# A change to a kernel

A Trainium2 kernel in Tile. Each change is traced through the code before it is run; then its result is given, and at the end why.

## The inputs

From the reference program:

~~~python
D_MODEL = 1024
BATCH = 1
SEQ = 1024
DEPTH = 1
GRID_W = 64
CTX_LEN = 256
S5_WIDTH = 512
S5_GROUP_CH = 16
S5_GROUPS = S5_WIDTH // S5_GROUP_CH
S5_STATE = 64
DT_MIN = 1e-3
DT_MAX = 1e-1
CONV_WIDTH = 512
CONV_K = 3
N_EXPERT_GROUPS = 4
EXPERTS_PER_GROUP = 8
N_EXPERTS = N_EXPERT_GROUPS * EXPERTS_PER_GROUP
EXPERT_FF = 512
TOP_K_IN_GROUP = 2
EXPERT_BLOCK = 128
IN_PROJ_WIDTH = S5_WIDTH + 3 * CONV_WIDTH + 2 * D_MODEL
ALPHA = (2.0 * DEPTH) ** 0.25
BETA = (8.0 * DEPTH) ** -0.25
LN_EPS = 1e-6
POS_BASE = 10000.0
kernel_name = 'hybrid_s5_shortconv_hmoe_prefix_block'
~~~

The reference program's inputs, by name, type and shape:

~~~text
x: float32 [1, 1024, 1024]
c: float32 [1, 1024]
ctx: float32 [1, 256, 1024]
c_ctx: float32 [1024]
w_ada: float32 [1, 1024, 6144]
b_ada: float32 [1, 6144]
w_in: float32 [1, 1024, 4096]
s5_log_dt_f: float32 [1, 32]
s5_a_re_f: float32 [1, 32, 64]
s5_a_im_f: float32 [1, 32, 64]
s5_b_re_f: float32 [1, 32, 64, 16]
s5_b_im_f: float32 [1, 32, 64, 16]
s5_c_re_f: float32 [1, 32, 16, 64]
s5_c_im_f: float32 [1, 32, 16, 64]
s5_log_dt_b: float32 [1, 32]
s5_a_re_b: float32 [1, 32, 64]
s5_a_im_b: float32 [1, 32, 64]
s5_b_re_b: float32 [1, 32, 64, 16]
s5_b_im_b: float32 [1, 32, 64, 16]
s5_c_re_b: float32 [1, 32, 16, 64]
s5_c_im_b: float32 [1, 32, 16, 64]
s5_d: float32 [1, 32, 16]
s5_w_glu_val: float32 [1, 512, 1024]
s5_w_glu_gate: float32 [1, 512, 1024]
conv_w: float32 [1, 3, 512]
conv_w_out: float32 [1, 512, 1024]
w_o: float32 [1, 1024, 1024]
ln1_g: float32 [1, 1024]
ln1_b: float32 [1, 1024]
router_w_group: float32 [1, 1024, 4]
router_b_group: float32 [1, 4]
router_w_expert: float32 [1, 1024, 32]
router_b_expert: float32 [1, 32]
exp_w_gate: float32 [1, 32, 1024, 512]
exp_w_up: float32 [1, 32, 1024, 512]
exp_w_down: float32 [1, 32, 512, 1024]
ln2_g: float32 [1, 1024]
ln2_b: float32 [1, 1024]
~~~

## The kernel

This version passes the check below. Parts that the changes do not touch are left out, as marked.

~~~python
import math
from itertools import count
from contextlib import ExitStack
import concourse.bass as bass
import concourse.tile as tile
from concourse import mybir
from concourse.masks import make_identity
from concourse._compat import with_exitstack
F32 = mybir.dt.float32
F32R = mybir.dt.float32r
BF16 = mybir.dt.bfloat16
I32 = mybir.dt.int32
# ... lines 13 to 17 left out
P = 128
T = 1024
D = 1024
NT = T // P
NK = D // P
NE = 32
FF = 512
NPAIR = 16
CH = 8
NJ = T // CH
NJC = 32
ALPHA = 2.0 ** 0.25
EPS = 1e-6
SLOTS = 128
NB = 8
# ... lines 33 to 43 left out
def block_kernel(ctx: ExitStack, tc: tile.TileContext, I, out):
    nc = tc.nc
    V, S, G, PE = nc.vector, nc.scalar, nc.gpsimd, nc.tensor
    def pool(stack, name, bufs=1, **kw):
        return stack.enter_context(tc.tile_pool(name=name, bufs=bufs, reuse_waits="tile", **kw))
    const = pool(ctx, "const")
    scratch = pool(ctx, "scratch", space=DRAM)
    ld = nc.sync.dma_start
    def dram(name, shape, dtype=F32):
        return scratch.tile(shape, dtype, tag=name, name=name)
    def sb(pl, name, shape, dtype=F32, **kw):
        return pl.tile(shape, dtype, tag=kw.pop("tag", name), name=name, **kw)
    xs_d = dram("xs_d", [NT, P, D])
    x1_d = dram("x1_d", [NT, P, D])
    h2_d = dram("h2_d", [T, D])
    y_d = dram("y_d", [2 * T, D])
# ... lines 60 to 65 left out
    ident = sb(const, "ident", [P, P])
# ... lines 67 to 69 left out
    neghalf = sb(const, "neghalf", [P, 1])
# ... lines 71 to 76 left out
    def split(hi, lo, src, eng=None):
        S.activation(hi, src, AF.Copy)
        (eng or V).tensor_tensor(lo, src, hi.bitcast(F32), op=ALU.subtract)
    def mm3(ps, a, b, first, last):
        PE.matmul(ps, a[0], b[0], start=first, stop=False)
        PE.matmul(ps, a[0], b[1], start=False, stop=False)
        PE.matmul(ps, a[1], b[0], start=False, stop=last)
    def ln_stats(pl, src):
        st = sb(pl, "st", [P, 2, 6])
        V.bn_stats(st[:, 0, :], src[:, 0:512])
        V.bn_stats(st[:, 1, :], src[:, 512:1024])
        mv = sb(pl, "mv", [P, 2])
        V.bn_aggr(mv, st)
        ve = sb(pl, "ve", [P, 1])
        V.tensor_scalar(ve, mv[:, 1:2], EPS, None, op0=ALU.add)
        rs = sb(pl, "rs", [P, 1])
        G.tensor_tensor(rs, ve, neghalf, op=ALU.pow)
        return mv[:, 0:1], rs
# ... lines 95 to 118 left out
        are, aim = sa[:, 0:2, :], sa[:, 2:4, :]
# ... lines 120 to 149 left out
        V.tensor_scalar(kk, th, INV2PI, MAGIC, op0=ALU.mult, op1=ALU.add)
        yield
        V.tensor_scalar(kk, kk, MAGIC, None, op0=ALU.subtract)
# ... lines 153 to 156 left out
        V.tensor_scalar(th, th, 0.5, None, op0=ALU.mult)
# ... lines 158 to 170 left out
        V.scalar_tensor_tensor(t1, sn, 1.0, th, op0=ALU.add, op1=ALU.mult)
        yield
        V.tensor_scalar(cs, cs, 1.0, None, op0=ALU.add)
        yield
        V.scalar_tensor_tensor(sn, t1, 2.0, cs, op0=ALU.mult, op1=ALU.mult)
# ... lines 176 to 292 left out
    def ada_sum(d):
        for v in range(2):
            PE.matmul(mt_ps[:, 2 * GN + d, v:v + 1], ACC[d][:, v], ones, start=True, stop=True)
    ACC = []
    PP = {}
    def pos_pe(x):
        if x < len(SEQ) and type(SEQ[x]) is int:
            PP[x] = sb(ps1, "pp", [P, 512])
            PE.matmul(PP[x], sel[:, SEQ[x], :], cemb, start=True, stop=True)
    def pos_pool(x):
        if x < len(SEQ) and type(SEQ[x]) is int:
            G.tensor_tensor(XT[x][:, 0:512], XT[x][:, 0:512], posr, op=ALU.add)
    def ln_a(x):
# ... lines 306 to 311 left out
        MR[x] = ln_stats(lp, xt)
    def ln_n(x):
        if x < len(SEQ):
            XN[x] = sb(lp, "xn", [P, D], bufs=3)
            V.tensor_scalar(XN[x], XT.pop(x), *MR.pop(x), op0=ALU.subtract, op1=ALU.mult)
    TM = {}
    def ln_t(x):
# ... lines 319 to 322 left out
        which = 0 if type(k) is int else 1
        for q in range(2):
            pt = sb(ps1, "tp", [P, 4, P], bufs=3)
            for z in range(4):
                PE.transpose(pt[:, z, :], xn[:, (4 * q + z) * P:(4 * q + z + 1) * P], ident)
            TM[x, q] = sb(lp, "tm", [P, 4, P], bufs=3)
            for z in range(4):
                c = 4 * q + z
                S.activation(TM[x, q][:, z, :], pt[:, z, :], AF.Identity,
                             scale=modT[:, 8 + c, which:which + 1], bias=modT[:, c, which:which + 1])
    def ln_h(x, q, eng):
# ... lines 334 to 336 left out
        off = k * P if type(k) is int else CO + k[1] * P
# ... lines 338 to 340 left out
        eng.tensor_tensor(b, tm, a.bitcast(F32), op=ALU.subtract)
# ... lines 342 to 345 left out
    def gemm_x(i):
# ... lines 347 to 349 left out
        S.activation(uj[:, :, i, :], pu.rearrange("p (g c) -> p g c", c=16), AF.Copy)
    UT, UC = {}, {}
    def ctx_gemm(m):
        pu = sb(ps1, "pu", [P, 512], bufs=2)
        for k in range(NK):
            mm3(pu[:, 0:256], (wuh[:, k, m * P:(m + 1) * P], wul[:, k, m * P:(m + 1) * P]),
                (hh[:, k, CO:T], hl[:, k, CO:T]), k == 0, k == NK - 1)
        UT[m] = sb(lp, "ut", [P, 256])
        S.activation(UT[m], pu[:, 0:256], AF.Copy)
    def ctx_t1(m):
        UC[m] = sb(ep, "ucj", [NJC, 8, CH, 16], bufs=2)
        for q in range(2):
            pt = sb(ps1, "tp", [P, 4, P], bufs=3)
            for z in range(4):
                s_ = 4 * q + z
                PE.transpose(pt[0:NJC, z, :], UT[m][:, s_ * NJC:(s_ + 1) * NJC], ident)
            V.tensor_copy(UC[m][:, :, 4 * q:4 * q + 4, :].rearrange("p g s c -> p s g c"),
                          pt[0:NJC].rearrange("p s (g c) -> p s g c", c=16))
    def ctx_t2(m):
        pt = sb(ps1, "tp", [P, 512], bufs=3)
        for z in range(8):
            PE.transpose(pt[:, z * NJC:(z + 1) * NJC], UC[m][:, z].rearrange("p s c -> p (s c)"), ident[0:NJC, 0:NJC])
# ... lines 372 to 378 left out
    def load_unit(i):
        if i < len(UNITS):
            UW[i] = sb(rawq, "raw", [P, NK, P])
            ld(UW[i], I["w_r"][COL[UNITS[i][0]] + UNITS[i][1]])
# ... lines 383 to 386 left out
    CO = T - 2 * P
# ... lines 388 to 391 left out
    def weave2(*gens):
        live = list(gens)
        while live:
            for g in list(live):
                if next(g, live) is live:
                    live.remove(g)
    load_g(0)
    ld(sa, I["s5_a"])
    load_d(0)
    load_g(1)
    ld(bT, I["b_adaT"])
    ld(posr, I["posr"])
    ld(cemb, I["cemb"])
    ld(sel, I["sel"])
# ... lines 406 to 416 left out
    ld(sbm, I["s5_b"])
    load_x(2)
    def take(g, n):
        for _ in range(n):
            if next(g, MARK) is MARK:
# ... lines 422 to 444 left out
    bTb = bT.unsqueeze(2).to_broadcast([P, 16, 2])
# ... lines 446 to 449 left out
    hp = pool(ph1, "hT", side="right")
    hh = sb(hp, "hh", [P, NK, T], F32R)
    hl = sb(hp, "hl", [P, NK, T], F32R)
# ... lines 453 to 468 left out
    for x, k in enumerate(SEQ):
# ... lines 470 to 473 left out
        if type(k) is int:
# ... lines 475 to 484 left out
        for _ in take(small, 1 if x < 7 else 18 if x == 7 else 3):
            pass
        if k == 6:
            se.close()
            gp = ExitStack()
            rawq = pool(gp, "rawq", 4, side="right")
            wq = pool(gp, "wq", 2, side="right")
# ... lines 492 to 495 left out
    sgp = pool(gp, "sgp", 3, side="right")
    acp = pool(gp, "acp", 1, side="right")
# ... lines 498 to 511 left out
    def post(i, n, pg):
        kind, m = UNITS[i]
        c = slice(n * 512, (n + 1) * 512)
        if kind == "m":
            sg = sb(sgp, "sg", [P, 512])
            S.activation(sg, pg, AF.Sigmoid)
            later(sig_d[m, :, c], sg)
        elif kind == "z":
            if n == 0:
                CV[m] = [sb(*((cvp, "z"), (cvp, "z"), (s5c, "uch"), (s5c, "ucl"))[m], [P, T])]
            S.activation(CV[m][0][:, c], pg, AF.Copy)
        elif kind == "c":
            v = CV[m][0]
            V.tensor_mul(v[:, c], pg, v[:, c])
            if n:
                ac = sb(acp, "ac", [P, T])
                CV[m].append(ac)
                w0, w1, w2 = (cw[:, q, m:m + 1] for q in range(3))
                S.activation(ac, v, AF.Copy, scale=w1)
                L = T - P
                def edge(t_, t0):
                    return t_[:, t0 * P:(t0 + 1) * P].rearrange("p (r j) -> p r j", j=8)
                a0, a7, v0, v7 = edge(ac, 0), edge(ac, 7), edge(v, 0), edge(v, 7)
                for o, a, b in ((ac[:, P:T], v[:, 0:L], w0), (ac[:, 0:L], v[:, P:T], w2),
# ... lines 536 to 543 left out
    def later(dst, src):
        DF.append((dst, src))
# ... lines 546 to 549 left out
    def half(before=(), after=()):
# ... lines 551 to 557 left out
        for f in before:
            next(f, None)
        pg = half_mm(i, n)
        post(i, n, pg)
        for f in after:
            next(f, None)
# ... lines 564 to 567 left out
    ld(scm, I["s5_c"])
    dm = sb(sp, "dm", [32, NPAIR])
    ld(dm, I["s5_d"])
    eye = sb(sp, "eye", [32, 16])
    ld(eye, I["eye"])
    ncim = sb(sp, "ncim", [P, 2, NPAIR, 16])
    QN = 4
    full = [P, QN, CH, 16]
# ... lines 576 to 579 left out
    def cmul(eng, n, q, tab, d, lo, a, b, c_, d_, op_re, op_im):
        sl = slice(QN * q, QN * q + QN)
        def pw(r):
            return tab[:, d, r, sl, lo:lo + CH].unsqueeze(3).to_broadcast(full)
        def mt(ap):
            return ap[:, sl].unsqueeze(2).to_broadcast(full)
        re, im = (sb(sp, f"c{n}{z}", full, bufs=2 - n) for z in "ri")
        x, y = (sb(sp, f"c{n}{z}", full) for z in "xy")
# ... lines 588 to 594 left out
    def prep_v(q, d):
        tab, lo = (pd, 1) if d == 0 else (pa, 0)
        br, bi = bb[:, 0, d], bb[:, 1, d]
        vv = cmul(V, 0, q, tab, d, lo, br, bi, bi, br, ALU.subtract, ALU.add)
        yield
        svh, svl = sb(sp, "svh", [P, 8, 2, 64], F32R), sb(sp, "svl", [P, 8, 2, 64], F32R)
        for r in range(2):
            pt = sb(pst, "t", [P, 4, P])
            for z in range(4):
                PE.transpose(pt[:, z, :], vv[r][:, z].rearrange("p a b -> p (a b)"), ident)
            split(svh[:, :, r], svl[:, :, r], pt.rearrange("p z (g n) -> p (z g) n", g=2))
        for n, s_ in enumerate((svh, svl)):
            later(w_d[q][n, :, :, d * P:(d + 1) * P].rearrange("g s n -> s g n"),
                  s_.bitcast(F32).rearrange("p g r n -> p g (r n)"))
    def prep_r(q):
        kk = sb(sk, "kk", [32, QN, 17, 16])
        sl = slice(QN * q, QN * q + QN)
# ... lines 612 to 615 left out
        V.tensor_tensor(dd, dm[:, sl].unsqueeze(2).to_broadcast([32, QN, 16]),
                        eye.unsqueeze(1).to_broadcast([32, QN, 16]), op=ALU.mult)
        rr = []
        for d in range(2):
            tab, lo = (pa, 1) if d == 0 else (pd, 0)
            cr, ci, ni = scm[:, d], scm[:, 2 + d], ncim[:, d]
            rr.append(cmul(G if d else V, d, q, tab, d, lo, cr, ci, ni, cr, ALU.subtract, ALU.subtract))
        yield
        for d in range(2):
            if d == 0:
                k0 = sb(pst, "t", [P, 512])[0:32, 0:QN * 16].rearrange("p (a b) -> p a b", a=QN)
                for z in range(QN):
                    for n, (d_, r) in enumerate(((0, 0), (0, 1), (1, 0), (1, 1))):
                        PE.matmul(k0[:, z, :], bpd[d_][:, r, z, :], (scm[:, d_] if r == 0 else ncim[:, d_])[:, QN * q + z, :],
# ... lines 630 to 632 left out
            for z in range(4):
                for r in range(2):
                    PE.matmul(pk[0:32, z, :], bpd[d][:, r, z, :],
                              rr[d][r][:, z].rearrange("p a b -> p (a b)"), start=(r == 0), stop=(r == 1))
            dst = kk[:, :, 9:17, :] if d == 0 else kk[:, :, 0:8, :]
            S.activation(dst, pk[0:32].rearrange("p a (t c) -> p a t c", t=CH), AF.Copy)
            rh, rl = (sb(sk, f"r{x}", [P, QN, 2, P], F32R) for x in "hl")
            for r in range(2):
                split(rh[:, :, r], rl[:, :, r], rr[d][r].rearrange("p q a b -> p q (a b)"), G if r else V)
            for n, s_ in enumerate((rh, rl)):
# ... lines 643 to 647 left out
        for n, s_ in enumerate((kh, kl)):
# ... lines 649 to 655 left out
    def ada_to(raw, pl):
        AR["raw"], AR["pl"] = raw, pl
    BR = {}
    def ada_rest(q):
        w = sb(*AR["raw"], [P, NK, P])
        ld(w, I["w_ada"][16 + q])
        yield
        if q % 2 == 0:
            BR[0] = sb(AR["pl"], "br", [1, 2 * P])
            ld(BR[0], I["b_ada"][0:1, 2048 + q * P:2048 + (q + 2) * P])
# ... lines 666 to 674 left out
        PE.matmul(pb[0:1, 0:P], ones, acc, start=True, stop=True)
        c = slice((q % 2) * P, (q % 2 + 1) * P)
# ... lines 677 to 681 left out
    def ada_start():
        g_ = next(aq, None)
        if g_ is not None:
            AQ.append(g_)
            next(g_)
    def ada_slot(more):
        if AC:
            next(AC.pop(0), None)
        if AQ:
            AC.append(AQ.pop(0))
            next(AC[0])
        if more:
            ada_start()
    AC = []
    ada_to((rawq, "raw"), acp)
    HP = 20
    before, after = [[] for _ in range(HP + 8)], [[] for _ in range(HP + 8)]
    for q in range(4):
        v0, v1, r = prep_v(q, 0), prep_v(q, 1), prep_r(q)
        b = 4 * q
        before[b].append(v0)
        before[b + 1].append(v1)
        after[b + 1].append(v0)
        before[b + 2].append(r)
        after[b + 2].append(v1)
        after[b + 3].append(r)
        after[b + 4].append(r)
        before[b + 6 if q < 3 else b + 5].append(r)
        if q < 3:
            after[b + 8].append(prep_m(q))
# ... lines 712 to 730 left out
    def in_a(pr, pt):
        for h in range(2):
            g = 2 * pr + h
            PE.transpose(pt[:, h * P:(h + 1) * P], uj[:, g].rearrange("p s c -> p (s c)"), ident)
# ... lines 735 to 737 left out
    def in_b(pr):
# ... lines 739 to 744 left out
        for h in range(2):
            pv = sb(pst, "t", [P, 512])
            mm3(pv[:, 0:384], (uh[:, h, :], ul[:, h, :]), (wh[:, h, :], wl[:, h, :]), True, True)
            pvs.append(pv)
# ... lines 749 to 752 left out
        for h in range(2):
            S.activation(vj[:, :, h, :], pvs[h][:, 0:256].rearrange("p (a b) -> p a b", a=4), AF.Copy)
# ... lines 755 to 757 left out
    def in_c(pr, pt):
# ... lines 759 to 761 left out
        for dr in range(4):
            PE.transpose(pv[:, dr, :], vj[:, dr].rearrange("p a b -> p (a b)"), ident)
        for dr in range(4):
            PE.transpose(pc[:, dr, :], vjc[:, dr].rearrange("p a b -> p (a b)"), ident[0:NJC, 0:NJC])
        for d in range(2):
            for src, dst, n in ((pv, vs, NJ), (pc, vc, NJC)):
                s_ = src[:, 2 * d:2 * d + 2, :]
                o_ = dst[:, 1:n + 1, :].rearrange("p j (d r q) -> p d r q j", d=2, r=2)[:, d, :, pr, :]
                if n == NJ:
                    S.activation(o_, s_ if d == 0 else s_[:, :, ::-1], AF.Copy)
                else:
                    V.tensor_copy(o_, s_ if d == 0 else s_[:, :, ::-1])
    def scan_step(buf, i):
        cur, new = (buf[:, i + x, :].rearrange("p (d r q) -> p d r q", d=2, r=2) for x in range(2))
        t = [sb(s5w, f"sa{d}", [P, 2, 2, NPAIR], bufs=2) for d in range(2)]
        for d in range(2):
            V.tensor_tensor(t[d], cur[:, d].unsqueeze(2).to_broadcast([P, 2, 2, NPAIR]), kc[:, d], op=ALU.mult)
# ... lines 779 to 784 left out
    for j in range(-2, NPAIR):
        if j == 0:
            next(prep_m(3))
# ... lines 788 to 810 left out
    def steps(n):
        for _ in range(n):
            next(sc_, None)
# ... lines 814 to 826 left out
    def ro_w(pr):
        if pr < NPAIR:
            for h in range(2):
                s_ = slice(64 * h, 64 * h + 64)
# ... lines 831 to 841 left out
    def ro_b(pr):
        r = rpad[pr % 2]
        sh_, sl_ = RS.pop(pr)
        py = sb(pst, "t", [P, 512])[:, 0:256]
        for dr in range(4):
            mm3(py, (sh_[:, dr, :], sl_[:, dr, :]), (r[:, 0, dr, :], r[:, 1, dr, :]), dr == 0, dr == 3)
        yv = uj[:, 2 * pr:2 * pr + 2].rearrange("p g s c -> p (g s c)")
        V.tensor_add(yv, yv, py)
        ro_w(pr + 2)
        if pr % 4 == 3:
            m = pr // 4
            S.activation(ys[:, m].rearrange("p t (g c) -> p t g c", c=16),
# ... lines 854 to 857 left out
    for pr in range(2):
        next(ro_a(pr))
    for j in range(12):
        flush()
        if j:
            next(ro_a(j + 1))
        if j % 2 == 0:
            half()
        next(ro_b(j))
# ... lines 867 to 873 left out
    gt = pool(gts, "gt", 2, side="right")
    ph4 = ExitStack()
    ga = pool(ph4, "ga", 3, side="right")
    yp = pool(ph4, "ya", side="right")
    yh, yl = sb(yp, "yh", [P, 4, T], F32R), sb(yp, "yl", [P, 4, T], F32R)
    gw = pool(ph4, "gw", 2, side="right")
    vp = pool(ph4, "va", side="right")
    vh, vl = sb(vp, "vh", [P, 4, T], F32R), sb(vp, "vl", [P, 4, T], F32R)
    gw2 = pool(ph4, "gw2", 2, side="right")
    pgs = ExitStack()
    psA = pool(pgs, "psA", 2, space=PSUM)
    def ya_t(m):
        for q in range(2):
            pt = sb(pst, "t", [P, 4, P])
            for z in range(4):
                PE.transpose(pt[:, z, :], ys[:, m, 4 * q + z, :], ident)
# ... lines 890 to 892 left out
    def glu_load(m, xs=(1, 2, 0)):
        for x in xs if m < NK else ():
            GR[m, x] = sb(ga, "gr", [P, 4, P])
            ld(GR[m, x], I[WN[x]][m])
# ... lines 897 to 903 left out
    def vb_split(i, eng):
        m, c = i // 2, slice((i % 2) * 512, (i % 2 + 1) * 512)
        split(vh[:, m, c], vl[:, m, c], GR.pop(("v", i)), eng)
    def sig_load(m, n):
        if m < NK:
            SG[m, n] = sb(gt, "sga", [P, 512]), sb(gt, "sgb", [P, 512])
            for t_, r in zip(SG[m, n], (m, 8 + m)):
                ld(t_, sig_d[r, :, n * 512:(n + 1) * 512])
    def glu_mm(m, n, x, ks=range(4)):
# ... lines 913 to 916 left out
        c = slice(n * 512, (n + 1) * 512)
        for k in ks:
            mm3(PS[m, n, x], (a[:, k, :], b[:, k, :]), (rh[:, k, c], rl[:, k, c]), k == 0, k == 3)
    def glu_post(m, n):
# ... lines 921 to 923 left out
        S.activation(sgm, pg, AF.Sigmoid)
        G.tensor_tensor(sgm, sgm, sga, op=ALU.mult)
# ... lines 926 to 932 left out
    next(ro_a(13))
    ya_t(0)
    next(ro_b(12))
    next(ro_a(14))
# ... lines 937 to 939 left out
    next(ro_b(13))
    next(ro_a(15))
# ... lines 942 to 946 left out
    next(ro_b(14))
    next(ro_b(15))
# ... lines 949 to 960 left out
    vb_load(7)
    vb_split(5, G)
    glu_load(0, (0,))
    vb_split(6, V)
    vb_split(7, G)
    for n in range(2):
        glu_mm(0, n, 2)
    glu_split(0, (0,), V)
    for n in range(2):
        sig_load(0, n)
    glu_load(1)
    ro.close()
    mid.close()
    late = pool(ctx, "late")
    g2 = sb(late, "g2b", [P, D])
    tbf = sb(late, "tbf", [P, 2, NE, 3])
    tbi = sb(late, "tbi", [P, 2, NE, 3], I32)
# ... lines 978 to 983 stand in the diff
    iota = sb(late, "iota", [P, 2 * P])
    iotab = sb(late, "iotab", [P, 2 * P], BF16)
    bigp = pool(ctx, "big", NT)
    MG = [sb(bigp, "raw", [P, 2, NK, P], F32R) for _ in range(NT)]
    ld(g2, mod_d[0].partition_broadcast(P))
    gxs = ExitStack()
    gx = pool(gxs, "gx", 2, side="right")
    ada_to((gx, "aw"), gx)
    for m in range(NK):
        glu_split(m + 1)
        glu_load(m + 2)
        if m == 7:
            for n in range(2):
                glu_mm(m, n, 0)
        for n in range(2):
            for x in range(3):
                if (m, n, x) not in PS:
# ... lines 1001 to 1011 left out
    xgs = [sb(gpool, "xg0", [P, D])]
    hip, lop = pool(ctx, "hi", NK), pool(ctx, "lo", NK)
    ph5 = ExitStack()
    o2 = pool(ph5, "o2", 2, side="right")
    op = pool(ph5, "wo", side="right")
    q1 = pool(ph5, "rq", side="right")
    def granule(dtype=F32R, x=0):
        a, b = (hip, lop) if x < NK else (hi2, lo2)
        return sb(a, "hi", [P, D], dtype), sb(b, "lo", [P, D], dtype)
    OW, WO = [], []
    for i in range(NK):
        OW.append(sb(lop, "lo", [P, D]) if i < 4 else sb(o2, ("tt", "x1")[i % 2], [P, D]))
        ld(OW[i], I["w_o"][i])
        if i == 3:
            flush()
    def wo_make(i, e1, e2):
        e1.tensor_tensor(OW[i], OW[i], g2, op=ALU.mult)
        WO.append(granule())
# ... lines 1030 to 1037 left out
        wo_make(i, G if i in (3, 6) else V, G if i == 4 else V)
    lg = sb(q1, "lg", [P, NT, 36])
    NX = 3
    G.memset(xgs[0], 0.0)
# ... lines 1042 to 1048 left out
    ld(l1g, I["ln1_g"].partition_broadcast(P))
    ld(l1b, I["ln1_b"].partition_broadcast(P))
    bc = {}
    for n, nm in ((1, "sh2"), (2, "sc2")):
        bc[nm] = sb(op, nm, [P, D])
        ld(bc[nm], mod_d[n].partition_broadcast(P))
    V.tensor_scalar(bc["sc2"], bc["sc2"], 1.0, None, op0=ALU.add)
    rw = sb(op, "rw", [P, NK, 36])
    ld(rw, I["w_rt"])
    rb = sb(op, "rb", [P, 36])
    ld(rb, I["b_rt"].partition_broadcast(P))
    ii = sb(o2, "ht", [P, NK, P], bufs=1)[:, 0:2].rearrange("p a b -> p (a b)").bitcast(I32)
    G.iota(ii, [[1, 2 * P]], base=0, channel_multiplier=0)
    V.tensor_copy(iota, ii)
    V.tensor_copy(iotab, ii)
    i128 = sb(q1, "i128", [P, 8])
    V.tensor_scalar(i128, iota[:, 0:8], -BIG, None, op0=ALU.add)
    io8 = iota[:, 0:8]
    pid = sb(q1, "pid", [P, 1], I32)
    G.iota(pid, [[0, 1]], base=0, channel_multiplier=1)
# ... lines 1069 to 1071 left out
    V.tensor_scalar(lt, iota[:, 0:P], pidf, None, op0=ALU.is_gt)
    onb = sb(q1, "onb", [P, P], BF16)
    V.memset(onb, 1.0)
    mb = sb(q1, "mb", [P, NT, NE], BF16)
    V.tensor_scalar(vals[:, :, :, 0].rearrange("p a b -> p (a b)"), pidf.to_broadcast([P, 2 * NT]), 1.0, None, op0=ALU.add)
    V.tensor_copy(vals[:, :, :, 1], iota[:, 0:NT].unsqueeze(2).to_broadcast([P, NT, 2]))
    V.tensor_copy(vals[:, :, :, 2], iota[:, 0:2].unsqueeze(1).to_broadcast([P, NT, 2]))
    def pick(pl, i, eng=V):
        rr = sb(pl, "rr", [P, 2, 6, NE], BF16, bufs=3)
        return rr, eng.tensor_tensor(rr, k2[:, i].unsqueeze(2).to_broadcast([P, 2, 6, NE]),
                                   vals[:, i].unsqueeze(3).to_broadcast([P, 2, 6, NE]), op=ALU.mult)
    def place(pl, i, b0, rr, ps, hold=None):
        oa = sb(pl, "oa", [P, 2, 2 * P], BF16, bufs=3)
        if b0:
            yield V.scalar_tensor_tensor(oa, iota.unsqueeze(1).to_broadcast([P, 2, 2 * P]), float(SLOTS * b0),
                                         rank[:, i].unsqueeze(2).to_broadcast([P, 2, 2 * P]), op0=ALU.add, op1=ALU.is_equal)
        else:
            for x in range(2):
                yield V.tensor_scalar(oa[:, x], iotab, rank[:, i, x:x + 1], None, op0=ALU.is_equal)
        if hold is not None:
            hold.append((i, oa, rr))
        else:
            place_pe(i, oa, rr, ps)
    def place_pe(i, oa, rr, ps):
        for x in range(2):
            for b in range(2):
                PE.matmul(ps[b], oa[:, x, b * P:(b + 1) * P], rr[:, x].rearrange("p f e -> p (f e)"),
                          start=(i == 0 and x == 0 and b == 0), stop=(i == NT - 1 and x == 1 and b == 1))
    def decode(pl, ps, out, ints):
        us = []
        for b in range(2):
            v = ps[b].rearrange("p (f e) -> p f e", f=6)
            u = sb(pl, f"u{b}", [P, 6, NE], bufs=1) if pl else sb(gt, "sgm", [P, 6, NE])
            us.append(u)
            V.tensor_copy(u[:, 0:2], v[:, 0:2])
            V.scalar_tensor_tensor(u[:, 0], u[:, 1], float(P), u[:, 0], op0=ALU.mult, op1=ALU.add)
            for dst in (out, ints)[::-1] if ints is not None else (out,):
                V.tensor_scalar(dst[:, b, :, 0], u[:, 0], -1.0, None, op0=ALU.add)
            yield
        for b, u in enumerate(us):
            V.tensor_copy(u[:, 2:6], ps[b].rearrange("p (f e) -> p f e", f=6)[:, 2:6])
            V.scalar_tensor_tensor(u[:, 2], u[:, 2], float(T), u[:, 0], op0=ALU.mult, op1=ALU.add)
            for dst in (out, ints) if ints is not None else (out,):
                V.tensor_scalar(dst[:, b, :, 1], u[:, 2], -1.0, None, op0=ALU.add)
            V.tensor_tensor(u[:, 3], u[:, 3], u[:, 4], op=ALU.add)
            V.tensor_tensor(out[:, b, :, 2], u[:, 3], u[:, 5], op=ALU.add)
# ... lines 1118 to 1121 left out
    def route(i0, n):
        def t(name, *w):
            return sb(q1, name, [P, 4] + list(w))[:, 0:n]
        def bro(ap, w):
            return ap.to_broadcast([P, n, w])
        def first_max(src, w, mx, oh):
            io = i128[:, 0:w].unsqueeze(1).to_broadcast([P, n, w])
            tmp, idx = t(f"tmp{w}", w), t(f"idx{w}", 1)
            yield V.tensor_reduce(mx, src, axis=AX.X, op=ALU.max)
            yield V.tensor_tensor(tmp, src, bro(mx, w), op=ALU.is_equal)
            yield V.scalar_tensor_tensor(tmp, tmp, -BIG, io8[:, 0:w].unsqueeze(1).to_broadcast([P, n, w]), op0=ALU.mult, op1=ALU.add)
            yield V.tensor_reduce(idx, tmp, axis=AX.X, op=ALU.min)
            yield V.tensor_tensor(oh, io, bro(idx, w), op=ALU.is_equal)
        ts = slice(i0, i0 + n)
# ... lines 1136 to 1138 left out
        k2r = sb(gt, "sgm", [P, n, 2, NE])
        es4 = k2r[:, :, 0, :].rearrange("p n (g e) -> p n g e", g=4)
        es, e2 = t("es", 8), t("e2", 8)
        yield V.tensor_tensor(es4, el.rearrange("p n (g e) -> p n g e", g=4), go.unsqueeze(3).to_broadcast([P, n, 4, 8]), op=ALU.mult)
# ... lines 1143 to 1146 left out
        for x, o_ in enumerate((o1, o2_)):
            yield V.tensor_tensor(k2[:, ts, x].rearrange("p n (g e) -> p n g e", g=4), go.unsqueeze(3).to_broadcast([P, n, 4, 8]),
                                  o_.unsqueeze(2).to_broadcast([P, n, 4, 8]), op=ALU.mult)
        yield V.tensor_tensor(mb[:, ts], k2[:, ts, 0], k2[:, ts, 1], op=ALU.add)
        pr = misc[:, 128:128 + 4 * NE].rearrange("p (n e) -> p n e", e=NE)
        ge, w1, w2, rs = t("ge", 4), t("w1", 2), t("w2", 2), t("rs", 1)
        yield V.tensor_tensor(ge, gl, bro(gm, 4), op=ALU.subtract)
        yield V.tensor_tensor(w1[:, :, 0:1], m2, m1, op=ALU.subtract)
        S.activation(ge, ge, AF.Exp)
        S.activation(w1[:, :, 1:2], w1[:, :, 0:1], AF.Exp)
        yield STOP
        for i in range(n):
            for j in range(i0 + i):
                PE.matmul(pr[:, i, :], onb, mb[:, j, :], start=(j == 0), stop=False)
            PE.matmul(pr[:, i, :], lt, mb[:, i0 + i, :], start=(i0 + i == 0), stop=True)
        yield STOP
        yield V.memset(w1[:, :, 0:1], 1.0)
        yield V.tensor_reduce(rs, w1, axis=AX.X, op=ALU.add)
        gs = t("gs", 1)
        yield V.tensor_reduce(gs, ge, axis=AX.X, op=ALU.add)
        yield V.tensor_tensor(rs, rs, gs, op=ALU.mult)
        yield V.reciprocal(rs, rs)
        yield V.tensor_tensor(w1, w1, bro(rs, 2), op=ALU.mult)
        yield V.tensor_copy(vals[:, ts, :, 3], w1)
        yield V.tensor_tensor(w2, w1, vals[:, ts, :, 3], op=ALU.subtract)
        yield V.tensor_copy(vals[:, ts, :, 4], w2)
        yield V.tensor_tensor(vals[:, ts, :, 5], w2, vals[:, ts, :, 4], op=ALU.subtract)
        yield V.tensor_tensor(k2r, k2[:, ts], pr[:, 0:n].unsqueeze(2).to_broadcast([P, n, 2, NE]), op=ALU.mult)
        yield V.tensor_reduce(rank[:, ts], k2r, axis=AX.X, op=ALU.add)
    def tables(i0, n, eng, hold=None):
        for i in range(i0, i0 + n):
            rr, op_ = pick(q1, i, eng)
            yield op_
            yield from place(q1, i, 0, rr, tabp, hold)
    def affine(dst, src, mu, rs, gain, bias, eng):
        V.scalar_tensor_tensor(dst, src, mu, gain, op0=ALU.subtract, op1=ALU.mult)
        if eng is V:
            V.scalar_tensor_tensor(dst, dst, rs, bias, op0=ALU.mult, op1=ALU.add)
        else:
            S.activation(dst, dst, AF.Copy, scale=rs)
            G.tensor_tensor(dst, dst, bias, op=ALU.add)
    def gemm_o(i, mid=()):
        mid = dict(mid)
        pm = [sb(ps5, f"pm{n}", [P, 512], bufs=2) for n in range(2)]
        for k, n in [(k, n) for k in range(NK) for n in range(2)] if i < NT - 1 else [(k, n) for n in range(2) for k in range(NK)]:
# ... lines 1192 to 1196 left out
    def stats(src, out, st=None, fill=()):
        if st is None:
            st = sb(o2, "st", [P, 2, 6], bufs=4)
            for n in range(2):
                V.bn_stats(st[:, n, :], src[:, n * 512:(n + 1) * 512])
                yield
        mv = sb(o2, "mv", [P, 2], bufs=4)
        V.bn_aggr(mv, st)
        yield
        ve = sb(o2, "ve", [P, 1], bufs=4)
        V.tensor_scalar(ve, mv[:, 1:2], EPS, None, op0=ALU.add)
        yield
        rs = sb(o2, "rs", [P, 1], bufs=4)
        G.tensor_tensor(rs, ve, neghalf, op=ALU.pow)
        for _ in range(4):
            next(fill, None) if fill else None
        out.extend((mv[:, 0:1], rs))
    def affine_h(dst, src, mu, rs, gain, bias):
        a, b = slice(0, 640), slice(640, 1024)
        for c in (b, a):
            V.scalar_tensor_tensor(dst[:, c], src[:, c], mu, gain[:, c], op0=ALU.subtract, op1=ALU.mult)
        S.activation(dst[:, b], dst[:, b], AF.Copy, scale=rs)
        G.tensor_tensor(dst[:, b], dst[:, b], bias[:, b], op=ALU.add)
        V.scalar_tensor_tensor(dst[:, a], dst[:, a], rs, bias[:, a], op0=ALU.mult, op1=ALU.add)
    def stage_a(i, fill=()):
        pm = PM.pop(i)
        xa = XA_.pop(i)
        tt = sb(o2, "tt", [P, D])
        for n in range(2):
            c = slice(n * 512, (n + 1) * 512)
            V.scalar_tensor_tensor(tt[:, c], xa[n], ALPHA, pm[n], op0=ALU.mult, op1=ALU.add)
            yield
        o = []
        yield from stats(tt, o, fill=fill)
# ... lines 1231 to 1233 left out
        ld(x1_d[i], X1[i])
    def stage_b(i, fill=()):
        x1 = X1.pop(i)
        o = []
        yield from stats(x1, o, fill=fill)
        h2 = H2[i] = sb(o2, "h2", [P, D])
        if i < 6:
            affine(h2, x1, *o, bc["sc2"], bc["sh2"], G)
# ... lines 1242 to 1245 left out
    def stage_ab(i, fill):
        pm = PM.pop(i)
        xa = XA_.pop(i)
        tt = sb(o2, "tt", [P, D])
        st = sb(o2, "st", [P, 2, 6], bufs=4)
        for n in range(2):
            c = slice(n * 512, (n + 1) * 512)
            V.scalar_tensor_tensor(tt[:, c], xa[n], ALPHA, pm[n], op0=ALU.mult, op1=ALU.add)
            V.bn_stats(st[:, n, :], tt[:, c])
        o = []
        x1 = sb(o2, "x1", [P, D])
        for _ in stats(tt, o, st, fill):
            pass
# ... lines 1259 to 1261 left out
        ld(x1_d[i], x1)
        o = []
        for _ in stats(x1, o, fill=fill):
            pass
# ... lines 1266 to 1268 left out
    HT = {}
    def stage_c1(i):
        ht = HT[i] = sb(o2, "ht", [P, NK, P], bufs=1)
        h2 = H2.pop(i)
        for q in range(2):
            pt = sb(ps5, "tp", [P, 4, P], bufs=2)
            for z in range(4):
                PE.transpose(pt[:, z, :], h2[:, (4 * q + z) * P:(4 * q + z + 1) * P], ident)
            S.activation(ht[:, 4 * q:4 * q + 4], pt, AF.Copy)
    def stage_c2(i):
        ht = HT.pop(i)
        pl = PL[i] = misc[:, 36 * (i % 3):36 * (i % 3) + 36]
        for k in range(NK):
            PE.matmul(pl, ht[:, k, :], rw[:, k, :], start=(k == 0), stop=(k == NK - 1))
    def logits(i, pl):
        V.tensor_add(lg[:, i, :], pl, rb)
        yield
    def weave(main, side, lead=0):
        for _ in range(lead):
            next(main, None)
        live = [main, side]
        while live:
            for g in list(live):
                if next(g, live) is live:
                    live.remove(g)
    POOL_LO = ((1, 1), (3, 1), (4, 1), (5, 1))
    RAW = {}
    seq = [8 * (x % 4) + x // 4 for x in range(NE)]
    order = []
# ... lines 1298 to 1308 stand in the diff
    def first_hi(x):
        i, n = divmod(x, 2)
        GR.append(granule())
        S.activation(GR[x][0], RAW[0, i][:, n * D:(n + 1) * D], AF.Copy)
    def first_lo(x, eng):
        i, n = divmod(x, 2)
        eng.tensor_tensor(GR[x][1], RAW[0, i][:, n * D:(n + 1) * D], GR[x][0].bitcast(F32), op=ALU.subtract)
        SP[0, i, n] = GR[x]
    def gather(xg, e, b):
        if e < NE:
            G.indirect_dma_start(out=xg, out_offset=None, in_=h2_d,
                                 in_offset=bass.IndirectOffsetOnAxis(ap=tbi[:, b, seq[e], 0:1], axis=0),
                                 bounds_check=T - 1, oob_is_err=False)
    PM = {}
    none = iter(())
    PL = {}
    def until_stop(g):
        for x in g:
            if x is STOP:
                return
            yield x
    def run(g):
        for _ in g:
            pass
# ... lines 1333 to 1339 left out
    held = []
# ... lines 1341 to 1344 left out
    for s in range(NT):
        if s + 1 < NT:
            load_xa(s + 1)
        if s == 2:
            ld(g2, mod_d[3].partition_broadcast(P))
# ... lines 1350 to 1359 left out
        if s >= 1:
            m.append(stage_a(s - 1, fill))
        if s >= 2:
            m.append(logits(s - 2, PL[s - 2]))
        if s >= 1:
            m.append(stage_b(s - 1, fill))
# ... lines 1366 to 1378 left out
    place_held()
    run(until_stop(r1))
    for x in range(5, 8):
        first_hi(x)
    take_lo(range(3), G)
    weave2(until_stop(r2), chain(tables(3, 1, G, held), r1))
    run(until_stop(r2))
    place_held()
    take_lo((3,), G)
    weave2(tables(4, 3, G), r2)
    run(tables(7, 1, G))
    dec = decode(None, tabp, tbf, tbi)
    next(dec)
    gather(xgs[0], 0, 0)
    run(dec)
    pc = misc[:, 128:128 + NE]
    for i in range(NT):
        PE.matmul(pc, onb, mb[:, i, :], start=(i == 0), stop=(i == NT - 1))
# ... lines 1397 to 1402 stand in the diff
    V.tensor_tensor(nbp[:, 0:NE - 1], nbs[:, 0:NE - 1], nbs[:, 1:NE], op=ALU.max)
    ph5.close()
    gts.close()
    mo = ExitStack()
    psm = pool(mo, "psm", space=PSUM)
    xgp = pool(mo, "xg", side="right")
    ws_ = ExitStack()
    wk = pool(ws_, "wk", side="right")
    hi2, lo2 = pool(mo, "hi2", 2), pool(mo, "lo2", 2)
    xos = [sb(xgp, f"xo{i}", [P, D]) for i in range(2)]
    xgs += [sb(xgp, f"xg{i}", [P, D]) for i in range(1, NX)]
    def spl(e, i, parts=(0, 1), refill=True):
        if e >= NE:
            return
        for n in parts:
            a, b = granule(x=next(gi) % (NK + 2))
            split(a, b, RAW[e, i][:, n * D:(n + 1) * D], G if (i, n) in POOL_LO else V)
            SP[e, i, n] = (a, b)
# ... lines 1421 to 1424 left out
    def piece(e, i, k, n):
        z, w = n * k // D, n * k % D
        return tuple(t_[:, w:w + n] for t_ in SP[e, i, z])
    def xhalf(xg, q, nm="x"):
        x = q if nm == "x" else 0
        xh, xl = sb(wk, f"{nm}h{x}", [P, 4, P], F32R), sb(wk, f"{nm}l{x}", [P, 4, P], F32R)
        pt = sb(psm, "tp", [P, 4, P], bufs=2)
        for z in range(4):
            PE.transpose(pt[:, z, :], xg[:, (4 * q + z) * P:(4 * q + z + 1) * P], ident)
# ... lines 1434 to 1436 left out
        for z in range(4):
            mm3(ps_, (xs[0][:, z, :], xs[1][:, z, :]), piece(e, 2 * q + o, z, FF), q == 0 and z == 0, q == 1 and z == 3)
    def act(pgu, nm="sg"):
        sg = sb(wk, nm, [P, FF])
        S.activation(sg, pgu[0], AF.Silu)
        V.tensor_mul(sg, sg, pgu[1])
        return sg
    def hsplit(hf, a="hh", b="hl"):
        a, b = sb(wk, a, [P, 4, P], F32R), sb(wk, b, [P, 4, P], F32R)
        pt = sb(psm, "tp", [P, 4, P], bufs=2)
        for k in range(4):
            PE.transpose(pt[:, k, :], hf[:, k * P:(k + 1) * P], ident)
        split(a, b, pt)
        return a, b
    def down(e, hs, py):
        for k in range(4):
            w = piece(e, 4 + k // 2, k % 2, D)
# ... lines 1454 to 1464 stand in the diff
        xs = xhalf(xos[e % 2], q, "o")
# ... lines 1466 to 1472 stand in the diff
        V.tensor_copy(sh[:, 0:NB - 3], full[:, 3:NB, seq[e], :])
        V.tensor_copy(full[:, 2:NB - 1, seq[e], :], sh[:, 0:NB - 3])
        gather(xos[0], e, 1)
        def tr(src, nm, n):
            o = sb(wk, nm, [P, 4, P])
            pt = sb(psm, "tp", [P, 4, P], bufs=2)
            for z in range(4):
                PE.transpose(pt[:, z, :], src[:, (4 * n + z) * P:(4 * n + z + 1) * P], ident)
            S.activation(o, pt, AF.Copy)
            return o
        for q in range(2):
            xt = tr(xos[0], "xf", q)
            for o in range(2):
                for z in range(4):
                    PE.matmul(banks[o], xt[:, z, :], wf[2 * (2 * q + o) + z // 2][:, (z % 2) * FF:(z % 2 + 1) * FF],
                              start=(q == 0 and z == 0), stop=(q == 1 and z == 3))
# ... lines 1489 to 1497 stand in the diff
            NBV[e] = load_nb(e)
        return NBV[e]
# ... lines 1500 to 1506 stand in the diff
    XB = xhalf(xgs[0], 1)
    for e in range(1, NX):
        G.memset(xgs[e], 0.0)
        gather(xgs[e], e, 0)
    for o in range(2):
        part(0, 0, o, XA, GU[0][o])
    for x in xos:
        G.memset(x, 0.0)
    take_lo((4, 5), V)
    for e in range(2):
        nb = get_nb(e)
        with tc.If(nb > 1):
# ... lines 1519 to 1530 stand in the diff
            XA = xhalf(xgs[(e + 1) % NX], 0)
        part(e, 1, 1, XB, A[1])
        spl(e + 1, 1)
        with tc.If(get_nb(e) > 1):
            over(e, 1, B)
            sgo = act(B, "so")
        sg = act(A)
        spl(e, 4)
        if nxt:
            part(e + 1, 0, 0, XA, B[0])
        hs = hsplit(sg)
        if e + 2 < NE:
# ... lines 1543 to 1548 stand in the diff
            part(e + 1, 0, 1, XA, B[1])
        with tc.If((load_pair(e) if nxt else get_nb(e)) > 1):
            with tc.If(get_nb(e) > 1):
                h_ = hsplit(sgo, "oh0", "ol0")
                banks = [sb(psm, "tp", [P, 512], bufs=2) for _ in range(2)]
                down(e, h_, banks)
                emit(banks, e, 1)
            if nxt:
                with tc.If(get_nb(e + 1) > 1):
                    over(e + 1, 0, A)
# ... lines 1559 to 1605 stand in the diff
    f = {k: np.asarray(v) for k, v in inputs.items()}
    c = np.ascontiguousarray
    o = {}
    o["x"] = c(f["x"][0].reshape(NJ, CH, D).transpose(1, 0, 2))
    o["ctx"] = c(f["ctx"][0].reshape(NJC, CH, D).transpose(1, 0, 2).reshape(2, P, D))
    o["cvec"] = c(np.stack([f["c"][0].reshape(NK, P), f["c_ctx"].reshape(NK, P)], -1).transpose(1, 0, 2))
    o["w_ada"] = c(f["w_ada"][0].reshape(NK, P, 48, P).transpose(2, 1, 0, 3))
    o["b_ada"] = c(f["b_ada"])
    o["b_adaT"] = c(f["b_ada"][0, :2048].reshape(16, P).T)
    w = f["w_in"][0]
    o["w_u"] = c(w[:, :512].reshape(4, 2, P, 512).transpose(0, 2, 1, 3))
    o["w_r"] = c(w[:, 512:].reshape(NK, P, 28, P).transpose(2, 1, 0, 3))
    def hn(a):
        return a.reshape((NPAIR, P) + a.shape[2:]).swapaxes(0, 1)
    a = []
    for nm in ("s5_a_re", "s5_a_im"):
        a += [hn(f[f"{nm}_{d}"][0]) for d in "fb"]
    a += [hn(np.repeat(f[f"s5_log_dt_{d}"][0][:, None], 64, 1)) for d in "fb"]
    o["s5_a"] = c(np.stack(a, 1))
    o["s5_b"] = c(np.stack([hn(f[f"s5_b_{r}_{d}"][0]) for r in ("re", "im") for d in "fb"], 1))
    o["s5_c"] = c(np.stack([hn(f[f"s5_c_{r}_{d}"][0].transpose(0, 2, 1)) for r in ("re", "im") for d in "fb"], 1))
    o["s5_d"] = c(f["s5_d"][0].reshape(NPAIR, 32).T)
# ... lines 1628 to 1631 left out
    for n in ("ln1_g", "ln1_b", "ln2_g", "ln2_b"):
# ... lines 1633 to 1635 left out
    ex = np.empty((NE, 6, P, 2048), f["exp_w_gate"].dtype)
    for x, n in enumerate(("exp_w_gate", "exp_w_up")):
        ex[:, x:4:2] = f[n][0].reshape(NE, 2, 4, P, FF).transpose(0, 1, 3, 2, 4).reshape(NE, 2, P, 2048)
    ex[:, 4:6] = f["exp_w_down"][0].reshape(NE, 2, 2, P, D).transpose(0, 1, 3, 2, 4).reshape(NE, 2, P, 2048)
    o["w_exp"] = ex
# ... lines 1641 to 1652 left out
def _build(nc, arrays):
    I = {n: nc.dram_tensor(f"in_{n}", a.shape, mybir.dt.from_np(a.dtype), kind="ExternalInput").ap()
         for n, a in arrays.items()}
    out = nc.dram_tensor("out_0", (NT, P, D), F32, kind="ExternalOutput").ap()
    with tile.TileContext(nc) as tc:
        block_kernel(tc, I, out)
def kernel(**inputs):
# ... lines 1660 to 1667 left out
    return np.ascontiguousarray(o.transpose(1, 0, 2)).reshape(1, T, D)
~~~

## The check

Each version is built for the chip and then run in the instruction-level simulator with its race detector on. The run must end, and the outputs must be finite and agree with the reference within bounds. A version can fail by a data race, a semaphore race, a deadlock, NaN or inf, wrong values, a read of memory that it has not written, or a refusal by the build. The simulator fills memory that was never written with NaN and refuses most reads of bytes that still belong to an earlier tile. Tile gives a tile its slot at its first write; tiles of one tag take their slots in the order in which the code first writes them, while other ready work may be reordered; a deadlock over slots is found when the kernel is built. The race detector takes semaphore waits and drains, with what follows from them, as order. Queue order serves between TensorE's matmuls and transposes, except in the row-tile case below; on another engine it does not order a compute instruction's write after an earlier compute instruction's read, whatever the distance. It also counts as data races, when nothing orders them, two engines on one PSUM bank and 32-partition quadrant, reads included; two matmuls from different row tiles of one tiling mode into one bank and quadrant; and two Pool instructions in which different Q7 cores both read or both write the same 16 partitions, the cores being counted from each operand's start partition. A wait on an engine's compute instruction covers its earlier compute instructions. Most reads of SBUF or PSUM bytes last written under another tensor's name are refused, padding included.

## Change 1, to the kernel above

~~~diff
--- before.py
+++ after.py
@@ -978,6 +978,7 @@
     nbi = sb(late, "nbi", [P, NE], I32)
     nbm = sb(late, "nbm", [P, 1], I32)
     nbp = sb(late, "nbp", [P, NE], I32)
+    nbr = sb(late, "nbr", [P, 1], I32)
     rank = sb(late, "rank", [P, NT, 2])
     k2 = sb(late, "k2", [P, NT, 2, NE], BF16)
     vals = sb(late, "vals", [P, NT, 2, 6], BF16)
@@ -1298,11 +1299,20 @@
     for e in range(NE + 1):
         order += [(e, 0), (e, 1), (e - 1, 4), (e - 1, 5), (e, 2), (e, 3)]
     ahead = iter([x for x in order if 0 <= x[0] < NE])
+    XL = []
     def dma_w():
         x = next(ahead, None)
         if x is not None:
             RAW[x] = sb(bigp, "raw", [P, 2 * D])
             ld(RAW[x], I["w_exp"][seq[x[0]], x[1]])
+        elif len(XL) < 5:
+            t_ = sb(bigp, "raw", [P, 2, D])
+            if len(XL) < 4:
+                ld(t_, x1_d[2 * len(XL):2 * len(XL) + 2].rearrange("t p d -> p t d"))
+            else:
+                ld(t_[:, 0], I["ln2_g"].partition_broadcast(P))
+                ld(t_[:, 1], I["ln2_b"].partition_broadcast(P))
+            XL.append(t_)
     GR = []
     SP = {}
     gi = count(NK)
@@ -1397,6 +1407,8 @@
     V.tensor_scalar(nbi, pc, 127.0, None, op0=ALU.add)
     V.tensor_scalar(nbi, nbi, 7, None, op0=ALU.logical_shift_right)
     V.tensor_reduce(nbm, nbi, axis=AX.X, op=ALU.max)
+    V.tensor_scalar(nbr, nbm, -1.0, None, op0=ALU.add)
+    V.tensor_tensor(nbr, nbr, nbi[:, seq[NE - 1]:seq[NE - 1] + 1], op=ALU.max)
     by_seq = nbi.rearrange("p (g m) -> p m g", g=4)
     nbs = sb(q1, "nbs", [P, NE], I32)
     V.tensor_copy(nbs.rearrange("p (m g) -> p m g", g=4), by_seq)
@@ -1454,11 +1466,15 @@
             for n in range(2):
                 c = slice(n * 512, (n + 1) * 512)
                 mm3(py[n], (hs[0][:, k, :], hs[1][:, k, :]), (w[0][:, c], w[1][:, c]), k == 0, k == 3)
-    def emit(py, e, b):
+    def weigh(py, e, b):
         yt = sb(wk, "yt", [P, D])
         for n in range(2):
             c = slice(n * 512, (n + 1) * 512)
             V.scalar_tensor_tensor(yt[:, c], py[n], tbf[:, b, seq[e], 2:3], g2[:, c], op0=ALU.mult, op1=ALU.mult)
+        return yt
+    def emit(py, e, b):
+        scatter(weigh(py, e, b), e, b)
+    def scatter(yt, e, b):
         G.indirect_dma_start(out=y_d, out_offset=bass.IndirectOffsetOnAxis(ap=tbi[:, b, seq[e], 1:2], axis=0),
                              in_=yt, in_offset=None, bounds_check=2 * T - 1, oob_is_err=False)
     def over(e, q, banks):
@@ -1466,7 +1482,7 @@
         for o in range(2):
             part(e, q, o, xs, banks[o])
     full = xgs[0][:, 0:NB * NE * 3].rearrange("p (b e f) -> p b e f", b=NB, e=NE)
-    def more(e, banks):
+    def more(e, banks, banks2):
         sh = sb(wk, "shift", [P, NB - 2, 3])
         V.tensor_copy(tbf[:, 1, seq[e], :], full[:, 2, seq[e], :])
         V.tensor_copy(tbi[:, 1, seq[e], :], full[:, 2, seq[e], :])
@@ -1489,9 +1505,9 @@
         ht = tr(act(banks, "so"), "xf", 0)
         for k in range(4):
             for n in range(2):
-                PE.matmul(ybank[n], ht[:, k, :], wf[8 + k][:, n * 512:(n + 1) * 512],
+                PE.matmul(banks2[n], ht[:, k, :], wf[8 + k][:, n * 512:(n + 1) * 512],
                           start=(k == 0), stop=(k == 3))
-        emit(ybank, e, 1)
+        emit(banks2, e, 1)
     NBV = {}
     def get_nb(e):
         if e not in NBV:
@@ -1500,7 +1516,7 @@
     def load_pair(e):
         return nc.values_load(nbp[0:1, e:e + 1], min_val=0, max_val=NB)
     def load_nb(e):
-        return nc.values_load(nbi[0:1, seq[e]:seq[e] + 1] if e >= 0 else nbm[0:1, :], min_val=0, max_val=NB)
+        return nc.values_load(nbi[0:1, seq[e]:seq[e] + 1] if type(e) is int else e[0:1, :], min_val=0, max_val=NB)
     GU = [[sb(psm, f"{x}{i}", [P, FF]) for x in "gu"] for i in range(2)]
     ybank = [sb(psm, f"y{n}", [P, 512]) for n in range(2)]
     XA = xhalf(xgs[0], 0)
@@ -1519,12 +1535,32 @@
             gather(xos[e], e, 1)
     take_lo((6, 7), G)
     gather(xgs[0], NX, 0)
+    zt = sb(wk, "yt", [P, D])
+    G.memset(zt, 0.0)
+    scatter(zt, NE - 1, 0)
     nb = get_nb(0)
     with tc.If(nb > 1):
         over(0, 0, GU[1])
     spl(1, 0)
+    YT = []
+    def y_load(i):
+        for n, y in enumerate(YT[i]):
+            ld(y, y_d[n * T + i * P:n * T + (i + 1) * P, :])
+    def y_raw():
+        y = sb(bigp, "raw", [P, 2, D])
+        YT.append((y[:, 0], y[:, 1]))
     for e in range(NE):
         nxt = e + 1 < NE
+        if not nxt:
+            nby = load_nb(nbr)
+            y_raw()
+            with tc.If(nby < 2):
+                y_load(0)
+            tk = sb(wk, "tk", [P, NT])
+            V.scalar_tensor_tensor(tk, iota[:, 0:NT], -float(P), tbf[:, 0, seq[e], 0:1].to_broadcast([P, NT]), op0=ALU.mult, op1=ALU.add)
+            oh = xgs[2]
+            for i in range(NT):
+                V.tensor_scalar(oh[:, i * P:(i + 1) * P], iota[:, 0:P], tk[:, i:i + 1], None, op0=ALU.is_equal)
         A, B = GU[e % 2], GU[(e + 1) % 2]
         part(e, 1, 0, XB, A[0])
         if nxt:
@@ -1543,6 +1579,14 @@
             with tc.If(get_nb(e + 2) > 1):
                 gather(xos[e % 2], e + 2, 1)
         spl(e, 5)
+        if not nxt:
+            for _ in range(2):
+                y_raw()
+            for _ in range(3, NT):
+                YT.append(granule(F32))
+            with tc.If(nby < 2):
+                for i in range(1, NT):
+                    y_load(i)
         if nxt:
             XB = xhalf(xgs[(e + 1) % NX], 1)
             gather(xgs[(e + 1) % NX], e + 1 + NX, 0)
@@ -1559,47 +1603,73 @@
         down(e, hs, ybank)
         spl(e + 1, 2)
         spl(e + 1, 3)
-        emit(ybank, e, 0)
+        if nxt:
+            emit(ybank, e, 0)
         spl(e + 2, 0)
-    XL = []
-    for i in range(4):
-        XL.append(sb(bigp, "raw", [P, 2, D]))
-        ld(XL[i], x1_d[2 * i:2 * i + 2].rearrange("t p d -> p t d"))
-    l2 = sb(bigp, "raw", [P, 2, D])
-    ld(l2[:, 0], I["ln2_g"].partition_broadcast(P))
-    ld(l2[:, 1], I["ln2_b"].partition_broadcast(P))
-    wf = sum([list(granule(F32)) for _ in range(6)], [])
-    nbx = load_nb(-1)
-    with tc.If(nbx > 2):
-        tp = [ybank[0][:, b * 192:(b + 1) * 192] for b in range(2)]
-        for b0 in range(2, NB, 2):
-            for i in range(NT):
-                rr, _ = pick(wk, i)
-                for _ in place(wk, i, b0, rr, tp):
+    wf = sum([list(y) for y in YT[2:]], [])
+    nbx = load_nb(nbm)
+    with tc.If(nby > 1):
+        with tc.If(nbx > 2):
+            tp = [GU[1][0][:, b * 192:(b + 1) * 192] for b in range(2)]
+            for b0 in range(2, NB, 2):
+                for i in range(NT):
+                    rr, _ = pick(wk, i)
+                    for _ in place(wk, i, b0, rr, tp):
+                        pass
+                for _ in decode(wk, tp, full[:, b0:b0 + 2], None):
                     pass
-            for _ in decode(wk, tp, full[:, b0:b0 + 2], None):
-                pass
-        for e in range(NE):
-            nb = load_nb(e)
-            with tc.If(nb > 2):
-                for i in range(12):
-                    ld(wf[i], I["w_exp"][seq[e], i // 2, :, (i % 2) * D:(i % 2 + 1) * D])
-                with tc.For_i(2, nb, 1):
-                    more(e, GU[0])
+            for e in range(NE):
+                nb = load_nb(e)
+                with tc.If(nb > 2):
+                    for i in range(12):
+                        ld(wf[i], I["w_exp"][seq[e], i // 2, :, (i % 2) * D:(i % 2 + 1) * D])
+                    with tc.For_i(2, nb, 1):
+                        more(e, GU[0], GU[1])
+        for i in range(NT):
+            y_load(i)
+    def y_add(i):
+        if i < NT:
+            G.tensor_tensor(YT[i][0], YT[i][0], YT[i][1], op=ALU.add)
+    def y_sum(i):
+        if i < NT:
+            V.scalar_tensor_tensor(XL[i // 2][:, i % 2], XL[i // 2][:, i % 2], ALPHA, YT[i][0], op0=ALU.mult, op1=ALU.add)
+    def y_pe(i):
+        if i < NT:
+            for n in range(2):
+                c = slice(n * 512, (n + 1) * 512)
+                PE.matmul(GU[i % 2][n], ident, XL[i // 2][:, i % 2, c], start=True, stop=False)
+                PE.matmul(GU[i % 2][n], oh[:, i * P:(i + 1) * P], yt[:, c], start=False, stop=True)
+    def bias(i):
+        x2 = YT[i][0]
+        G.tensor_tensor(x2, x2, XL[4][:, 1], op=ALU.add)
+        ld(out[i], x2)
+    for i in range(3):
+        y_add(i)
+    y_sum(0)
+    y_sum(1)
+    yt = weigh(ybank, NE - 1, 0)
+    y_pe(0)
+    y_pe(1)
+    for i in range(NT):
+        st = sb(wk, "st", [P, 2, 6], bufs=2)
+        for n in range(2):
+            V.bn_stats(st[:, n, :], GU[i % 2][n])
+        mv, ve, rs = sb(wk, "mv", [P, 2], bufs=2), sb(wk, "ve", [P, 1], bufs=2), sb(wk, "rs", [P, 1], bufs=2)
+        V.bn_aggr(mv, st)
+        V.tensor_scalar(ve, mv[:, 1:2], EPS, None, op0=ALU.add)
+        G.tensor_tensor(rs, ve, neghalf, op=ALU.pow)
+        y_sum(i + 2)
+        for n in range(2):
+            c = slice(n * 512, (n + 1) * 512)
+            V.scalar_tensor_tensor(YT[i][0][:, c], GU[i % 2][n], mv[:, 0:1], XL[4][:, 0, c], op0=ALU.subtract, op1=ALU.mult)
+        y_pe(i + 2)
+        S.activation(YT[i][0], YT[i][0], AF.Copy, scale=rs)
+        if i:
+            bias(i - 1)
+        y_add(i + 3)
+    bias(NT - 1)
     m1.close()
     ws_.close()
-    tl_ = pool(mo, "tail", 2, side="right")
-    for i in range(NT):
-        ys_ = granule(F32)
-        for n, y in enumerate(ys_):
-            ld(y, y_d[n * T + i * P:n * T + (i + 1) * P, :])
-        xa = XL[i // 2][:, i % 2]
-        ya, x2 = sb(tl_, "ya", [P, D]), sb(tl_, "x2", [P, D])
-        G.tensor_tensor(ya, ys_[0], ys_[1], op=ALU.add)
-        V.scalar_tensor_tensor(ya, xa, ALPHA, ya, op0=ALU.mult, op1=ALU.add)
-        mu, rs = ln_stats(tl_, ya)
-        affine(x2, ya, mu, rs, l2[:, 0], l2[:, 1], V)
-        S.dma_start(out[i], x2)
     mo.close()
 def _layout(inputs):
     import numpy as np
~~~

### Trace

1. Hunks in order.
- `nbr`, [P,1] I32, is added to pool `late`.
- `dma_w` gains five `XL` tiles of tag `raw` (bigp, NT = 8 slots) once the weights are exhausted.
- `nbr = max(nbm-1, nbi[seq[31]])` is added.
- `emit` is divided into `weigh` (tag `yt`) and `scatter`.
- `more` takes `banks2` in place of `ybank`.
- `load_nb` takes a tile or an int.
- `zt` is zeroed and scattered to expert 31's rows of `y_d`.
- `YT`, `y_load` and `y_raw` appear. At e = 31 there is an `If(nby < 2)` that loads YT[0], and the one-hot `oh = xgs[2]` is built.
- After `spl(31,5)` come two more `y_raw` calls, five `granule(F32)` calls (tags `hi`, `lo`), and a second `If(nby < 2)` that loads YT[1..7].
- The last `emit` is dropped for e = 31. The tail is rewritten over GU, XL and YT, and pool `tail` is removed.

2. Do the integers of `nbr` agree with the branches? `seq[31] = 8*3+7 = 31`. nby < 2 means nbm <= 2 and expert 31 has at most one block. Then no `more` runs and `emit(banks, 31, 1)` does not run, so an early read of y_d misses no scatter. Scatters of e <= 30 are traced before it, and y_d is a tile of pool `scratch`, so the dependency is tracked. With nby > 1, the loads stand after the `more` loop. One of the two branches always loads YT. The guards are complementary: `nby < 2` and `nby > 1`.

3. Are expert 31's rows of y_d written? `scatter(zt, NE - 1, 0)` writes zeros at `tbi[:,0,31,1]`. Block 1 and later blocks are still emitted to their rows. Block 0's rows therefore read 0, and the product comes through PE instead. Empty slots carry the same index -1 as in the old emit with its bounds check. Nothing is left unwritten here.

4. Is the one-hot right? `decode` gives `tbf[...,0] = 128*i + p`, or -1 when empty. `tk[s,i] = tok - 128*i`. For tok = 300: i = 2 gives 44, matching column 44 of block 2; i = 0 gives 300, no match; i = 7 gives -596, no match. For -1 nothing matches. The lhsT `oh[:, i*P:(i+1)*P]` is [slot, token] and the rhs `yt` is [slot, 512], giving [token, 512]. Shapes and dtypes (F32 with F32) agree, and the output is one bank of 2 KiB.

5. Is `xgs[2]` free at e = 31? Expert 31 uses 31 % 3 = 1, expert 30 uses 0, expert 29 uses 2. The next gather into index 2 would be expert 32, refused by `if e < NE`. `full` views xgs[0]. The overwrite comes after the last reader of expert 29.

6. Does ybank survive the tail `If`? `tp` now lies in GU[1][0], `more` accumulates in GU[0] and then in `banks2 = GU[1]`, and `emit(banks2...)` reads GU[1]. `weigh(ybank, 31, 0)` follows. `tbf[:, 0]` is not touched by `more`, which writes only `tbf[:, 1]`. The value is kept.

7. The tail loop. Before it: y_add 0, 1, 2; y_sum 0, 1; y_pe 0, 1. Trip 0: stats from GU[0], y_sum(2), the affine reads GU[0], y_pe(2) writes GU[0] afterwards, y_add(3). Trip 3: stats on GU[1], y_sum(5) after y_add(5) of trip 2, y_pe(5). Trip 7: the guards `i < NT` stop all three. Result: ((x-mu)*g)*rs + b, with YT[i][0] rewritten only after y_sum has consumed it. VectorE has one PSUM input per instruction, and GpSimd touches none. Values agree with the old tail.

8. Slots of `raw`. Weights take 192 tiles, in the order (31,0), (31,1), (30,4), (30,5), (31,2), (31,3), (31,4), (31,5). At the start of e = 31, only (31,4) and (31,5) are unsplit, so with five XL tiles and YT[0] there are 2+5+1 = 8. After `spl(31,4)` and `spl(31,5)`, two more fit: 5+3 = 8. The refill lines in spl are left out, but the count is within 8 wherever the XL loads fall.

9. Slots of `hi`: do five `granule(F32)` calls fit? `granule` has default x = 0, and `a, b = (hip, lop) if x < NK else (hi2, lo2)`, so all five pairs go to hip and lop, eight slots each. Who is live there when the second `If(nby < 2)` is reached? `gi = count(NK)` starts at 8. The first eight pairs are GR for (0,0..3). The other 384-8 = 376 pairs draw g = 8..383. The last ones are (30,5) = 374, 375; (31,2) = 376, 377; (31,3) = 378, 379; (31,4) = 380, 381; (31,5) = 382, 383.

10. g % 10 for 380..383 is 0, 1, 2, 3, so all four pairs of w_down for expert 31 sit in hip/lop. 378 and 379 give 8 and 9, in hi2/lo2. The last eight hip tiles are thus 374..377 and 380..383. `piece(e, 4 + k // 2, ...)` in `down` is the reader of 380..383.

11. When are those released? Both `down(e, h_, banks)` (inside the later `If(... > 1)`) and `down(e, hs, ybank)` stand after the `If(nby < 2)` that holds `y_load(1..7)`. First writes by trip: YT[3], YT[4], YT[5], YT[6] take the four slots of 374..377, whose readers `down(30)` and `part(31,1,0)` are behind. YT[7] is the fifth: 4 live + 5 = 9 > 8. Its slot must come from 380, which waits for both `down` calls of expert 31.

12. Could the scheduler move them ahead? An `If` is scheduled as one unit, and nothing outside interleaves with it. One reader of 380 lies in a second `If` behind the first. The first block needs a slot that only the later block and the code after it can release. Reordering whole `If` units would be needed, and nothing printed shows that. The two spare slots of hi2/lo2, free after `part(31,1,1)` and `over(31,1,B)`, are not asked for because x is 0.

13. Weighing: arithmetic, coverage of y_d, the PSUM reuse and the `raw` slots close. The `hi`/`lo` slots come out one short at YT[7], on every input, since it is a matter of building. The doubt left is whether whole blocks may change places. The forecast is a slot deadlock found at build.

Verdict before the run: it deadlocks (chance of passing: 24 in 100).

### Result

The version deadlocked.

~~~text
DeadlockException: Deadlock detected!
Tile hi_19270 (needed by I-19280, BassTileConditionalBlock from kernel.py::1587) is waiting for a slot of tag 'hi' (without tag= or offset=, a tile's tag is its name) of pool 'hi' (bufs=8); only 4 of that tag's slots are held (by hi_19243, hi_19247, hi_19260, hi_19264), but this control-flow block can't start until as many are free as its body uses.
If the tiles on a line above must be live at the same time, raise bufs= for their tag or give some of them another tag.
  line 1735, in kernel: _build(nc, arrays)
  line 1727, in _build: with tile.TileContext(nc) as tc:
~~~

## Trying a fix

Steps 9 to 11 found it: the block at kernel.py::1587 needs five `hi` slots, while the four held tiles leave four of bufs=8. One of the five `granule(F32)` pairs has to come from `hi2`/`lo2`, whose readers are already behind.

~~~diff
--- before.py
+++ after.py
@@ -1583,6 +1583,6 @@
             for _ in range(2):
                 y_raw()
-            for _ in range(3, NT):
-                YT.append(granule(F32))
+            for i in range(3, NT):
+                YT.append(granule(F32, NK if i == NT - 1 else 0))
             with tc.If(nby < 2):
                 for i in range(1, NT):
~~~

The block now asks for four slots each of `hi` and `lo` in the eight-slot pools, beside the four pairs that `down` still reads, and one of two in `hi2` and `lo2`. There the pairs of (31,3) were last read by `part(31,1,1)` and `over(31,1,B)`, both earlier. No space is added, and `wf` still gets twelve tiles. The risk is a later fault in the rewritten tail that the deadlock hid. Chance of passing: 83 in 100.

The patched version passed the check.

The run confirms that the whole build, with the rewritten tail, passes the check; the patched version was not run on a chip. The patch cures the fault for the check: YT[7] draws its pair from `hi2`/`lo2`, and the other four fit. It gives up no part of the change, since YT[1] to YT[7] are still loaded before `down` where `nby < 2`. The twelve entries of `wf` are ten tiles from `granule` and the two halves of one `raw` tile, not twelve tiles. Moving the block behind both `down` calls would also free slots, but would lose that early load.

## Why change 1 failed

The rule that decides the case comes from the message: this control-flow block cannot start until as many slots of the tag are free as its body uses. The block therefore cannot take four slots and wait inside for the fifth, and the tiles that hold the rest have their last readers in later code. The replaced tail also called `granule(F32)`, but after the expert loop, where all expert weights had been read.

On a chip. The build stops while the instructions are being ordered, so no program exists and nothing reaches a chip.

The trace in hindsight. Steps 9 to 11 decided it, and their count holds. The trip-by-trip account in step 11 and "one short at YT[7]" in step 13 do not: by the message only four slots were held, so no YT tile had taken one, and the block waited as a whole for all five. Step 8 rested on left-out refill lines of `spl`, and step 12 left open whether whole blocks may change places. The failed build settles step 12 for this case. The patched version passed with the `raw` slots and the passes of steps 2 to 7 unchanged. That hi_19270 is one of the five YT tiles is likely; which one the message does not say.

To carry over. When a change loads extra tiles inside a conditional block from a shared tag, and tiles of that tag that the block does not use still hold slots because their last readers come after the block, require the slots that are left to cover every tile of the tag that the block's body first writes. Check default arguments that choose the pool.
